# A change to a kernel

A Trainium2 kernel in Tile for eight cores. Each change is traced through the code before it is run; then its result is given, and at the end why.

## The inputs

From the reference program:

~~~python
D_MODEL = 1024
BATCH = 1
SEQ = 256
DEPTH = 2
CHUNK = 64
HEAD_DIM = 64
SWA_HEADS = 8
SWA_KV_HEADS = 2
SWA_WINDOW = 128
WINDOW_CHUNKS = SWA_WINDOW // CHUNK
NUM_BUCKETS = 32
MAX_DISTANCE = 128
GLA_HEADS = 4
GLA_DK = 64
GLA_DV = 128
GLA_GATE_RANK = 16
GLA_GATE_TAU = 16.0
CONV_CH = 512
CONV_K = 3
BRANCH_WIDTH = 512
N_BRANCH = 3
MEM_LEN = 256
X_HEADS = 4
X_HEAD_DIM = D_MODEL // X_HEADS
DENSE_FF = 2816
N_EXPERTS = 8
TOP_K = 2
EXPERT_FF = 3584
MOE_BLOCK = 128
N_DENSE = (DEPTH + 1) // 2
N_MOE = DEPTH // 2
LN_EPS = 1e-5
DEEPNORM_ALPHA = (2 * DEPTH) ** 0.25
DEEPNORM_BETA = (8 * DEPTH) ** -0.25
IN_SPLITS = [SWA_HEADS * HEAD_DIM, SWA_KV_HEADS * HEAD_DIM, SWA_KV_HEADS * HEAD_DIM,
             GLA_HEADS * GLA_DK, GLA_HEADS * GLA_DK, GLA_HEADS * GLA_DV, GLA_HEADS * GLA_DV, GLA_GATE_RANK,
             CONV_CH, CONV_CH, CONV_CH,
             N_BRANCH * D_MODEL]
D_IN = sum(IN_SPLITS)
kernel_name = 'hybrid_gated_swa_gla_conv_moe_deepnorm'
~~~

The reference program's inputs, by name, type and shape, before any split over the cores:

~~~text
x: bfloat16 [1, 256, 1024]
mem: bfloat16 [1, 256, 1024]
w_in: bfloat16 [2, 1024, 6928]
b_merge: bfloat16 [2, 3, 1024]
attn_sink: bfloat16 [2, 8]
rel_bias: bfloat16 [32, 8]
w_alpha2: bfloat16 [2, 16, 256]
b_alpha2: bfloat16 [2, 256]
gla_gain: bfloat16 [2, 512]
conv_w: bfloat16 [2, 3, 512]
w_branch: bfloat16 [2, 3, 512, 1024]
w_out: bfloat16 [2, 1024, 1024]
ln1_g: bfloat16 [2, 1024]
ln1_b: bfloat16 [2, 1024]
w_xq: bfloat16 [2, 1024, 1024]
w_xkv: bfloat16 [2, 1024, 2048]
w_xo: bfloat16 [2, 1024, 1024]
ln2_g: bfloat16 [2, 1024]
ln2_b: bfloat16 [2, 1024]
w_ff_gu: bfloat16 [1, 1024, 5632]
w_ff_d: bfloat16 [1, 2816, 1024]
w_router: bfloat16 [1, 1024, 8]
b_router: bfloat16 [1, 8]
w_e_gu: bfloat16 [1, 8, 1024, 7168]
w_e_d: bfloat16 [1, 8, 3584, 1024]
ln3_g: bfloat16 [2, 1024]
ln3_b: bfloat16 [2, 1024]
~~~

## The kernel

This version passes the check below. Parts that the changes do not touch are left out, as marked.

~~~python
import numpy as np
import ml_dtypes
import concourse.bass as bass
from concourse import mybir
BF = mybir.dt.bfloat16
F32 = mybir.dt.float32
AF = mybir.ActivationFunctionType
OP = mybir.AluOpType
AX = mybir.AxisListType
MESH = ("core_a", "core_b", "hbm")
ALLG = [list(range(8))]
ALPHA = float(4 ** 0.25)
EPS = 1e-5
NB = 88
PACE = 100
DBG = None
def input_shard_spec():
    return {
        "b_merge": (None, None, MESH),
        "attn_sink": (None, MESH),
        "rel_bias": (None, MESH),
        "w_alpha2": (None, None, ("core_a", "core_b")),
        "b_alpha2": (None, ("core_a", "core_b")),
        "gla_gain": (None, MESH),
        "conv_w": (None, None, MESH),
        "w_branch": (None, None, None, MESH),
        "w_xq": (None, None, ("core_a", "core_b")),
        "w_xo": (None, ("core_a", "core_b"), "hbm"),
        "w_ff_d": (None, MESH, None),
        "w_e_gu": (None, MESH, None, None),
        "w_e_d": (None, MESH, None, None),
    }
def _bucket_onehot():
    rel = np.arange(-127, 64)
    nb, max_exact = 16, 8
    ret = (rel > 0).astype(np.int32) * nb
    n = np.abs(rel)
    large = max_exact + (np.log(np.maximum(n, 1) / max_exact) / np.log(128 / max_exact)
                         * (nb - max_exact)).astype(np.int32)
    large = np.minimum(large, nb - 1)
    b = ret + np.where(n < max_exact, n, large)
    oh = np.zeros((32, 192), np.float32)
    oh[b, np.arange(191)] = 1.0
    return oh
def kernel(tc, ins, outs):
    nc = tc.nc
    V, S, G, T, D = nc.vector, nc.scalar, nc.gpsimd, nc.tensor, nc.sync
    out = outs[0]
    dbg = DBG
    def mm(o, l, r, start, stop, pos=None):
        T.matmul(o, lhsT=l, rhs=r, start=start, stop=stop, tile_position=pos)
    def act(o, i, f, bias=0.0, scale=1.0, acc=None):
        S.activation(o, i, f, bias=bias, scale=scale, accum_out=acc)
    def stt(o, a, s, b, op0, op1, acc=None):
        V.scalar_tensor_tensor(o, a, s, b, op0, op1, accum_out=acc)
    p128 = np.arange(128)
    c_ident = np.eye(128, dtype=np.float32)
    c_bones = (p128[:, None] % 32 == p128[None, :] % 32).astype(np.float32) / 1024.0
    c_U = ((p128[:, None] > p128[None, :]) & (p128[:, None] // 64 == p128[None, :] // 64)).astype(np.float32) / 16.0
    c_CI = np.zeros((128, 2), np.float32)
    c_CI[:64, 0] = 1 / 16.0
    c_CI[64:, 1] = 1 / 16.0
    c_iota = np.tile(np.arange(1, 129, dtype=np.float32)[None], (128, 1))
    c_E = np.zeros((128, 2, 128), np.float32)
    for sh in range(2):
        for p in range(128):
            c_E[p, sh, (2 * sh + p // 32 % 2) * 32 + p % 32] = 1.0
    c_bf = np.concatenate([c_ident, c_U, c_CI, np.ones((128, 64), np.float32), c_iota, c_E.reshape(128, 256)], 1).astype(ml_dtypes.bfloat16)
    c_lt = ((p128[:, None] < 32) & (p128[:, None] < (p128[None, :] % 32))).astype(np.float32)
    c_all = np.repeat((p128[:, None] < 32).astype(np.float32), 8, 1)
    c_rep = np.zeros((128, 128), np.float32)
    for t in range(32):
        c_rep[t, t::32] = 1.0
    c_f32 = np.concatenate([c_bones, c_lt, c_rep, c_ident, c_all], 1)
    d_bf = nc.inline_tensor(c_bf, name="cbf")
    d_f32 = nc.inline_tensor(c_f32, name="cf32")
    d_oh = nc.inline_tensor(_bucket_onehot().astype(ml_dtypes.bfloat16), name="coh")
    d_line = nc.dram_tensor("biasline", [64 * 192 + 64], BF)
    pid = D.partition_id()
    with tc.sbuf_pool(name="R1", bufs=1) as R1, \
# ... lines 81 to 85 left out
        def ps(dtype=F32):
            return pp.tile([128, 512 if dtype == F32 else 1024], dtype, name="bank", tag="bank")
        def st(shape, dtype, name, tag=None, bufs=1):
            return sb.tile(shape, dtype, name=name, tag=tag or name, bufs=bufs)
        cnts = {}
        tbo = {}
        tbn = [5 * 16384]
        def tb(shape, dtype, key, at=None):
            n = int(np.prod(shape[1:])) * (4 if dtype == F32 else 2)
            n = (n + 31) // 32 * 32
            if key not in tbo:
                if at is not None:
                    tbo[key] = tbo[at]
                else:
                    tbo[key] = tbn[0]
                    tbn[0] += n
                    assert tbn[0] <= 7 * 16384, (key, tbn[0])
            cnts[key] = cnts.get(key, -1) + 1
            return R1.tile(shape, dtype, name=f"{key}_{cnts[key]}", offset=tbo[key])
        d3o = {}
        d3n = [45056]
        def d3(shape, dtype, key):
            n = int(np.prod(shape[1:])) * (4 if dtype == F32 else 2)
            if key not in d3o:
                d3o[key] = d3n[0]
                d3n[0] += n
                assert d3n[0] <= 57344, (key, d3n[0])
            cnts[key] = cnts.get(key, -1) + 1
            return R2.tile(shape, dtype, name=f"{key}_{cnts[key]}", offset=d3o[key])
        S.preload_act_table_set("natural_log_exp_and_others")
        for key, n in (("rc", 4096), ("rab", 4096), ("wbr", 2048), ("wbc", 2048), ("wfd2", 2048)):
            tbo[key] = tbn[0]
            tbn[0] += n
        cbf = st([128, 706], BF, "cbf")
        cf = st([128, 520], F32, "cf")
        S.dma_start(out=cbf[:], in_=d_bf[:, :])
        ident, Umat, CI, ones64 = cbf[:, 0:128], cbf[:, 128:256], cbf[:, 256:258], cbf[:, 258:322]
        bones, ltm, rep, identf, allm = (cf[:, 0:128], cf[:, 128:256], cf[:, 256:384],
                                                 cf[:, 384:512], cf[:, 512:520])
        iota1 = cbf[:, 322:322 + NB]
        Esel = [cbf[:, 450:578], cbf[:, 578:706]]
        xtok = R1.tile([128, 2, 1024], BF, name="xtok", offset=0)
        for tt in range(2):
            S.dma_start(out=xtok[:, tt, :], in_=ins["x"][0, tt * 128:(tt + 1) * 128, :])
        xg = st([128, 256], BF, "xg")
        rb = st([32, 1], BF, "rb")
        oh = st([32, 192], BF, "oh")
        with nc.allow_non_contiguous_dma(reason="tiny parameter vectors"):
            S.dma_start(out=rb[:], in_=ins["rel_bias"][:, :])
        S.dma_start(out=oh[:], in_=d_oh[:, :])
        def ldw(o, i):
            D.dma_start(out=o, in_=i)
            D.nop(cycle_cnt=PACE)
        def load_win(l):
            W = R3.tile([128, 8, 1104], BF, name=f"win{l}", offset=0)
            src = ins["w_in"][l]
            def ld(c0, n, off):
                kk = 8 if n == 16 else 4 if n == 64 else 2
                for k in range(0, 8, kk):
                    ldw(W[:, k:k + kk, c0:c0 + n], src[k * 128:(k + kk) * 128, bass.ds(off, n)].rearrange("(k p) c -> p k c", p=128))
            p2 = pid // 2
            p4 = pid // 4
            ld(384, 64, 3344 + pid * 64)
            ld(448, 16, 2304)
            ld(0, 64, pid * 64)
            ld(64, 64, 512 + p4 * 64)
            ld(128, 64, 768 + p2 * 64)
            ld(192, 64, 1792 + pid * 64)
            ld(464, 64, 640 + p4 * 64)
            ld(528, 64, 1024 + p2 * 64)
            ld(592, 64, 1280 + pid * 64)
            ld(656, 64, 1280 + (p2 * 4 + 1 - pid) * 64)
            ld(256, 64, 2320 + pid * 64)
            ld(320, 64, 2832 + pid * 64)
            for i in range(3):
                ld(720 + 128 * i, 128, 3856 + 1024 * i + pid * 128)
            return W
        W0 = load_win(0)
        for g in range(4):
            D.dma_start(out=xg[32 * g:32 * g + 32, :], in_=ins["x"][0, bass.ds(pid * 32, 32), 256 * g:256 * g + 256])
        small = {}
        def load_small(name, shape, src, eng=None):
            t = st(shape, BF, name)
            (eng or G).dma_start(out=t[:], in_=src)
            small[name] = t
            return t
# ... lines 172 to 178 left out
        def load_ln(idx, eng):
            t = st([128, 2, 256], BF, f"lnc{idx}", tag="lnc", bufs=2)
            for j, nm in enumerate(("g", "b")):
                src = ins[f"ln{idx % 3 + 1}_{nm}"][idx // 3].rearrange("(g c) -> g c", g=4)
                eng.dma_start(out=t[:, j, :], in_=src.unsqueeze(1).to_broadcast([4, 32, 256]))
            return t
# ... lines 185 to 200 left out
        xr = st([128, 8, 2, 4, 32], BF, "xr0", tag="xr")
        for tt in range(2):
# ... lines 203 to 211 left out
        bl = ps()
        mm(bl[0:64, 0:192], rbb[:], oh[:], True, True)
        line = tb([64, 192], BF, "line", at="rab")
        V.tensor_copy(line[:], bl[0:64, 0:192])
        dl = d_line[:]
        S.dma_start(out=dl[0:64 * 192].rearrange("(p c) -> p c", p=64), in_=line[:])
        bias = st([128, 2, 128], BF, "bias")
        biasb = tb([64, 128], BF, "biasb", at="wbc")
        skew = dl[63:63 + 64 * 191].rearrange("(p c) -> p c", c=191)[:, 0:128]
        S.dma_start(out=biasb[:], in_=skew)
        for h in range(2):
            for c in range(2):
                V.tensor_copy(bias[64 * h:64 * h + 64, c, :], biasb[:])
        V.memset(bias[0:64, 0, 0:64], -1e30)
        def load_wbr(l):
            t = tb([128, 8, 128], BF, "wbr")
            tcw = tb([64, 8, 128], BF, "wbc")
            for i in range(3):
                dst = t[64 * i:64 * i + 64, :, :] if i < 2 else tcw[:]
                for r in range(0, 8, 4):
                    D.dma_start(out=dst[:, r:r + 4, :],
                                in_=ins["w_branch"][l, i, r * 64:r * 64 + 256].rearrange("(r p) c -> p r c", p=64))
            return t, tcw
        def load_wout(l):
            t = R2.tile([128, 8, 1024], BF, name=f"wout{l}", offset=l * 16384)
            for k in range(8):
                for h in range(2):
                    ldw(t[:, k, h * 512:h * 512 + 512], ins["w_out"][l, k * 128:k * 128 + 128, h * 512:h * 512 + 512])
            return t
        GU6 = 3 * 16384
        GU4 = 4 * 16384
        def fold_load(l):
            wk = R1.tile([128, 8, 256], BF, name=f"wk{l}", offset=GU6)
            wv = R1.tile([128, 8, 256], BF, name=f"wv{l}", offset=GU6 + 4096)
            wq = R1.tile([128, 8, 256], BF, name=f"wq{l}", offset=GU6 + 8192)
            wo = R1.tile([128, 2, 512], BF, name=f"wo{l}", offset=GU6 + 12288)
# ... lines 248 to 260 left out
        memT = R1.tile([128, 8, 256], BF, name="memT", offset=GU4)
        def mem_load():
            t = tb([128, 2, 1024], BF, "memt", at="rc")
            for h in range(2):
                D.dma_start(out=t[:, h, :], in_=ins["mem"][0, h * 128:h * 128 + 128, :])
            return t
        def mem_T(memt):
            for h in range(2):
                tp = ps(BF)
                for kt in range(8):
                    T.transpose(tp[:, kt * 128:kt * 128 + 128], memt[:, h, kt * 128:kt * 128 + 128], ident)
                (V.tensor_copy if h else S.copy)(memT[:, :, h * 128:h * 128 + 128], tp[:].rearrange("p (k m) -> p k m", k=8))
        def fold_tiles(l):
            o0 = GU4 + 4096
            kT = R1.tile([128, 2, 256], BF, name=f"kT{l}", offset=o0)
            vT = R1.tile([128, 2, 256], BF, name=f"vT{l}", offset=o0 + 1024)
            wqT = R1.tile([128, 2, 1024], BF, name=f"wqT{l}", offset=o0 + 2048)
            A = R2.tile([128, 8, 256], BF, name=f"A{l}", offset=32768 + l * 6144)
            B = R2.tile([128, 2, 512], BF, name=f"B{l}", offset=32768 + 4096 + l * 6144)
            return kT, vT, wqT, A, B
        def fold_kv(w, dst):
            b = ps()
            for db in range(2):
                for kt in range(8):
                    mm(b[:, db * 256:db * 256 + 256], w[:, kt, db * 128:db * 128 + 128], memT[:, kt, :], kt == 0, kt == 7)
            S.copy(dst[:].rearrange("p d m -> p (d m)"), b[:])
        def fold_qT(wq, wqT):
            for db in range(2):
                tq = ps(BF)
                for kt in range(8):
                    T.transpose(tq[:, kt * 128:kt * 128 + 128], wq[:, kt, db * 128:db * 128 + 128], ident)
                (V.tensor_copy if db else S.copy)(wqT[:, db, :], tq[:])
        def fold_A(A, wqT, kT):
            for hh in range(4):
                a = ps()
                for k in range(2):
                    kt = hh * 2 + k
                    for db in range(2):
                        mm(a[:, k * 256:k * 256 + 256], wqT[:, db, kt * 128:kt * 128 + 128], kT[:, db, :], db == 0, db == 1)
                (V.tensor_copy if hh % 2 else S.copy)(A[:, hh * 2:hh * 2 + 2, :].rearrange("p k m -> p (k m)"), a[:])
        def fold_B(B, vT, wo):
            for mh in range(2):
                a = ps()
                for db in range(2):
                    mm(a[:], vT[:, db, mh * 128:mh * 128 + 128], wo[:, db, :], db == 0, db == 1)
                (V.tensor_copy if mh else S.copy)(B[:, mh, :], a[:])
        def allgather(dst, src):
            with tc.collective(replica_groups=ALLG, shared_outs=[dst], sems=1) as cc:
                inc = cc.remote_dma_broadcast_einops(dst, src, remote_sem=cc.sems[0], repeat="R p f -> S p R f")
                cc.wait_inc(cc.sems[0], inc, acquire=[dst])
        def alltoall(dst, src, pat):
            with tc.collective(replica_groups=ALLG, shared_outs=[dst], sems=1) as cc:
                inc = cc.remote_dma_broadcast_einops(dst, src, remote_sem=cc.sems[0], rearrange=pat)
                cc.wait_inc(cc.sems[0], inc, acquire=[dst])
        def layer_norm(hps, xres, idx, need_f32=True):
            lnc = lncs[idx]
            r = st([128, 256], F32, "lr")
            stats = st([128, 2], F32, "lstats")
            stt(r[:], xres, ALPHA, hps, OP.mult, OP.add, acc=stats[:, 0:1])
            p = ps()
            act(p[:, 256:512], r[:], AF.Square, acc=stats[:, 1:2])
            mm(p[:, 0:2], bones, stats[:], True, True)
            mv = st([128, 2], F32, "lmv")
            V.tensor_copy(mv[:], p[:, 0:2])
            nv = st([128, 1], F32, "lnv")
            stt(nv[:], mv[:, 0:1], mv[:, 0:1], mv[:, 1:2], OP.mult, OP.subtract)
            lg = st([128, 1], F32, "llg")
            act(lg[:], nv[:], AF.Ln, bias=epst[:], scale=-1.0)
            rs = st([128, 1], F32, "lrs")
            act(rs[:], lg[:], AF.Exp, scale=-0.5)
            t = st([128, 256], F32, "lt")
            stt(t[:], r[:], mv[:, 0:1], lnc[:, 0, :], OP.subtract, OP.mult)
            xb = st([128, 256], BF, "xb")
            stt(xb[:], t[:], rs[:], lnc[:, 1, :], OP.mult, OP.add)
            xf = None
            if need_f32:
                xf = st([128, 256], F32, "xf", bufs=2)
                stt(xf[:], t[:], rs[:], lnc[:, 1, :], OP.mult, OP.add)
            if idx + 2 < 6:
                lncs[idx + 2] = load_ln(idx + 2, D)
            return xb, xf
        def transpose2(xb):
            tp = ps(BF)
            for h in range(2):
                T.transpose(tp[:, h * 128:h * 128 + 128], xb[:, h * 128:h * 128 + 128], ident)
            xT = st([128, 256], BF, "xT")
            S.copy(xT[:, 0:128], tp[:, 0:128])
            V.tensor_copy(xT[:, 128:256], tp[:, 128:256])
            return xT
        def sum8_psum(recv):
            p = ps()
            for r in range(8):
                mm(p[:, 0:256], ident, recv[:, r, :], r == 0, r == 7)
            return p
        def mixer(l, xr, W):
            tbo.setdefault("eg", None)
            if tbo["eg"] is None:
                tbo["eg"] = tbn[0]
                tbn[0] += 512
            def xk(kt):
                g, h = kt // 2, kt % 2
                return xr[:, :, h, g, :]
            def chm(c0, n):
                p = ps()
                for kt in range(8):
                    mm(p[0:n, 0:256], W[:, kt, c0:c0 + n], xk(kt), kt == 0, kt == 7)
                return p
            p3 = chm(384, 80)
            blr = tb([32, 256], BF, "blr")
            V.memset(blr[:], 1.0)
# ... lines 371 to 375 left out
            V.tensor_copy(q[:], p0[0:64, 0:256])
            S.copy(kp[:, 64:320], p0[64:128, 0:256])
            pz = ps()
            for tt in range(2):
                mm(pz[:, tt * 64:tt * 64 + 64], blr[0:17, tt * 128:tt * 128 + 128], wa[0:17, l, :], True, True)
            az = tb([128, 128], F32, "az")
            mz = tb([128, 128], F32, "mz", at="eg")
            V.tensor_scalar(mz[:], pz[:, 0:128], 0.0, 2.0, OP.min, OP.mult)
            V.tensor_tensor(az[:], mz[:], pz[:, 0:128], OP.subtract)
            act(az[:], az[:], AF.Exp)
            act(az[:], az[:], AF.Ln, bias=onet[:])
            la = tb([128, 2, 64], BF, "la")
            stt(la[:].rearrange("p a b -> p (a b)"), mz[:], 0.5, az[:], OP.mult, OP.subtract)
            p1 = chm(128, 128)
            gq = tb([64, 256], BF, "gq")
            psc = ps()
            for c in range(4):
                par, tt = c % 2, c // 2
                mm(psc[64 * par:64 * par + 64, tt * 128:tt * 128 + 128], q[:, c * 64:c * 64 + 64],
                   kp[:, c * 64:c * 64 + 128], True, True, pos=(0, 64 * par))
            ptok = [ps(), ps()]
            for tt in range(2):
                for kt in range(8):
                    for r in range(4):
                        mm(ptok[tt][32 * r:32 * r + 32, 0:256], xr[:, tt * 4 + r, kt % 2, kt // 2, :], W[:, kt, 464:720],
                           kt == 0, kt == 7, pos=(0, 32 * r))
            pg = ps()
            mm(pg[:, 0:128], Umat, la[:].rearrange("p a b -> p (a b)"), True, True)
            pd = ps()
            for tt in range(2):
                mm(pd[0:64, 2 * tt:2 * tt + 2], la[:, tt, :], CI, True, True)
            eg = tb([128, 128], F32, "eg")
            act(eg[:], pg[:, 0:128], AF.Exp)
            dec = tb([64, 4], F32, "dec")
            act(dec[:], pd[0:64, 0:4], AF.Exp)
            kh = tb([128, 2, 64], BF, "kh")
            gv = tb([128, 2, 128], BF, "gv")
            for tt in range(2):
                V.tensor_tensor(kh[:, tt, :], ptok[tt][:, 64:128], eg[:, tt * 64:tt * 64 + 64], OP.mult)
                S.copy(gv[:, tt, :], ptok[tt][:, 128:256])
            s = tb([128, 2, 128], F32, "s")
            stt(s[:].rearrange("p a b -> p (a b)"), psc[:, 0:256], 0.125, bias[:].rearrange("p a b -> p (a b)"), OP.mult, OP.add)
            mx = tb([128, 2], F32, "mx")
            V.reduce_max(mx[:], s[:], axis=AX.X)
# ... lines 420 to 441 left out
            ccs = tb([64, 256], F32, "ccs")
            S.copy(ccs[:], p2[64:128, 0:256])
            u = tb([64, 258], F32, "u")
            V.memset(u[:, 0:2], 0.0)
            V.tensor_tensor(u[:, 2:258], ccs[:], p3[0:64, 0:256], OP.mult)
            pu = [ps(), ps()]
            for c in range(4):
                par, tt = c % 2, c // 2
                mm(pu[par][0:64, tt * 128:tt * 128 + 128], kh[64 * par:64 * par + 64, tt, :],
                   gv[64 * par:64 * par + 64, tt, :], True, True, pos=(64 * par, 0))
            sf = tb([64, 4, 128], F32, "sf")
            sbf = tb([64, 4, 128], BF, "sbf")
            V.tensor_copy(sf[:, 0, :], pu[0][0:64, 0:128])
            for c in range(1, 4):
                par, tt = c % 2, c // 2
                stt(sf[:, c, :], sf[:, c - 1, :], dec[:, c:c + 1], pu[par][0:64, tt * 128:tt * 128 + 128], OP.mult, OP.add)
            for c in range(4):
                S.copy(sbf[:, c, :], sf[:, c, :])
            ac = tb([64, 256], F32, "ac")
            V.tensor_scalar(ac[:], u[:, 2:258], cw[:, l, 2:3], None, OP.mult)
            stt(ac[:], u[:, 1:257], cw[:, l, 1:2], ac[:], OP.mult, OP.add)
            stt(ac[:], u[:, 0:256], cw[:, l, 0:1], ac[:], OP.mult, OP.add)
            V.tensor_tensor(yc[:], ac[:], p2[0:64, 0:256], OP.mult)
            S.mul(gq[:], p1[0:64, 0:256], 0.125)
            eb = tb([64, 256], F32, "eb")
# ... lines 467 to 482 left out
            for c in range(4):
                par, tt = c % 2, c // 2
                if c == 0:
                    mm(po[0:64, 0:64], vs[64:128, 0, :], pT[64:128, 0, 0:64], True, True, pos=(64, 0))
                else:
                    v = vs[:, 1, :] if c == 2 else vt[:, tt, :]
                    mm(po[0:64, c * 64:c * 64 + 64], v, pT[:, tt, 64 * par:64 * par + 64], True, True)
            pog = ps()
            for c in range(3):
                mm(pog[:, c * 64:c * 64 + 64], sbf[:, c, :], gq[:, c * 64:c * 64 + 64], True, True)
            pgt1 = chm(720, 128)
            mm(pog[:, 192:256], sbf[:, 3, :], gq[:, 192:256], True, True)
            sq = tb([128, 256], BF, "sq")
            act(sq[:], pog[:, 0:256], AF.Square)
            pss = ps()
            mm(pss[0:64, 0:256], ones64, sq[:], True, True)
            rg = tb([64, 256], F32, "rg")
            act(rg[:], pss[0:64, 0:256], AF.Ln, scale=1.0 / 128.0, bias=epst[0:64, :])
# ... lines 501 to 503 left out
            V.tensor_tensor(yab[64:128, :], brs[:], rg[:], OP.mult)
            with tc.collective(replica_groups=ALLG, shared_outs=[rc[:], rab[:]], sems=2) as cc:
                i1 = cc.remote_dma_broadcast_einops(rc[:], yc[:], remote_sem=cc.sems[0], repeat="R p f -> S p R f")
                i2 = cc.remote_dma_broadcast_einops(rab[:], yab[:], remote_sem=cc.sems[1], repeat="R p f -> S p R f")
                cc.wait_inc(cc.sems[0], i1, acquire=[rc[:]])
                cc.wait_inc(cc.sems[1], i2, acquire=[rab[:]])
            pgt2 = chm(720 + 128, 128)
            for i, pgt in ((2, pgt0), (0, pgt1), (1, pgt2)):
                act(eg3[:, i, :], pgt[:, 0:256], AF.Exp, bias=nbm[:, l, i:i + 1], scale=-1.0)
                act(eg3[:, i, :], eg3[:, i, :], AF.Ln, bias=onet[:])
                act(eg3[:, i, :], eg3[:, i, :], AF.Exp, scale=-1.0)
            return rc, rab, eg3
        def merge(l, rc, rab, eg3, wbr, wbc, wout, fill=None):
            pc = ps()
            for r in range(8):
                mm(pc[:, 0:256], wbc[:, r, :], rc[:, r, :], r == 0, r == 7, pos=(0, 0))
            m = d3([128, 256], F32, "m")
            V.tensor_tensor(m[:], pc[:, 0:256], eg3[:, 2, :], OP.mult)
            pa, pb = ps(), ps()
            for r in range(8):
                mm(pa[:, 0:256], wbr[0:64, r, :], rab[0:64, r, :], r == 0, r == 7, pos=(0, 0))
                mm(pb[:, 0:256], wbr[64:128, r, :], rab[64:128, r, :], r == 0, r == 7, pos=(64, 0))
            ma = d3([128, 256], F32, "ma")
            mb = d3([128, 256], F32, "mb")
            V.tensor_tensor(ma[:], pa[:, 0:256], eg3[:, 0, :], OP.mult)
            V.tensor_tensor(mb[:], pb[:, 0:256], eg3[:, 1, :], OP.mult)
            V.tensor_tensor(m[:], m[:], ma[:], OP.add)
            mT = d3([128, 256], BF, "mT")
            V.tensor_tensor(mT[:], m[:], mb[:], OP.add)
            rm = st([128, 8, 32], BF, f"rm{l}", tag="rm")
            alltoall(rm[:], mT[:], "R p (S t) -> S p R t")
            if fill:
                fill()
            ph = ps()
            for k in range(8):
                for g in range(4):
                    mm(ph[32 * g:32 * g + 32, 0:256], rm[:, k, :], wout[:, k, g * 256:g * 256 + 256], k == 0, k == 7, pos=(0, 32 * g))
            return ph
        def gather_xT(xb, nm):
            xT = transpose2(xb)
            xr = st([128, 8, 2, 4, 32], BF, nm, tag="xr")
            allgather(xr[:].rearrange("p r h g t -> p r (h g t)"), xT[:])
            return xr
        def cross(l, xr, A, B, fill=None):
            psc = [ps(), ps()]
            for tt in range(2):
                for kt in range(8):
                    for r in range(4):
                        mm(psc[tt][32 * r:32 * r + 32, 0:256], xr[:, tt * 4 + r, kt % 2, kt // 2, :], A[:, kt, :],
                           kt == 0, kt == 7, pos=(0, 32 * r))
            nm = st([128, 2], F32, "xnm")
            dn = st([128, 2], F32, "xdn")
            p = d3([128, 2, 256], F32, "xp")
            pb = d3([128, 2, 256], BF, "xpb")
            pT = d3([128, 2, 256], BF, "xpT")
            for tt in range(2):
                V.reduce_max(nm[:, tt:tt + 1], psc[tt][:, 0:256], axis=AX.X)
                V.tensor_scalar(nm[:, tt:tt + 1], nm[:, tt:tt + 1], -1.0 / 16.0, None, OP.mult)
                act(p[:, tt, :], psc[tt][:, 0:256], AF.Exp, bias=nm[:, tt:tt + 1], scale=1.0 / 16.0, acc=dn[:, tt:tt + 1])
                V.reciprocal(dn[:, tt:tt + 1], dn[:, tt:tt + 1])
                V.tensor_scalar(pb[:, tt, :], p[:, tt, :], dn[:, tt:tt + 1], None, OP.mult)
                tp = ps(BF)
                for mh in range(2):
                    T.transpose(tp[:, mh * 128:mh * 128 + 128], pb[:, tt, mh * 128:mh * 128 + 128], ident)
                (V.tensor_copy if tt else S.copy)(pT[:, :, tt * 128:tt * 128 + 128], tp[:, 0:256].rearrange("p (a b) -> p a b", a=2))
            pS = tb([128, 8, 256], BF, f"pSx{l}", at="rc")
            for s2 in range(4):
                py = ps()
                for s1 in range(2):
                    sl = s2 * 2 + s1
                    for mh in range(2):
                        for g in range(2):
                            o = 64 * mh + 32 * g
                            mm(py[o:o + 32, s1 * 256:s1 * 256 + 256], pT[:, mh, sl * 32:sl * 32 + 32],
                               B[:, mh, g * 256:g * 256 + 256], True, True, pos=(0, o))
                (V.tensor_copy if s2 % 2 else S.copy)(pS[:, 2 * s2:2 * s2 + 2, :].rearrange("p a b -> p (a b)"), py[:])
            pR = tb([128, 8, 256], BF, f"pRx{l}", at="rab")
            alltoall(pR[:], pS[:], "R p S f -> S p R f")
            if fill:
                fill()
            ph = ps()
            for r in range(8):
                mm(ph[:, 0:256], Esel[r % 2], pR[:, r, :], r == 0, r == 7)
            return ph
# ... lines 588 to 590 left out
        D.dma_start(out=cf[:], in_=d_f32[:, :])
# ... lines 592 to 594 left out
        wfg = R1.tile([128, 8, 704], BF, name="wfg", offset=2 * 16384)
        wfd01 = R1.tile([128, 2, 1024], BF, name="wfd01", offset=2 * 16384 + 11264)
# ... lines 597 to 606 left out
        def load_gu(j):
            t = R1.tile([128, 8, 2, 512], BF, name=f"gu{j}", offset=j * 16384)
            for k in range(8):
                for u in range(2):
                    ldw(t[:, k, u, :], ins["w_e_gu"][0, 0, k * 128:k * 128 + 128, u * 3584 + j * 512:u * 3584 + j * 512 + 512])
            gu[j] = t
# ... lines 613 to 626 left out
        xr = gather_xT(x1b, "xrc0")
        fold_kv(fw0[1], vT0)
        fold_B(B0, vT0, fw0[3])
        def fill0():
            fold_kv(fw1[0], kT1)
        ph = cross(0, xr, A0, B0, fill0)
        fold_qT(fw1[2], wqT1)
        x2b, x2f = layer_norm(ph[:, 0:256], x1f[:], 1)
        xr1 = gather_xT(x2b, "xr1")
        fold_A(A1, wqT1, kT1)
        hT = tb([128, 3, 256], BF, "hT", at="sf")
        for j in range(3):
            n = 128 if j < 2 else 96
            pgu = [ps(), ps()]
            for u in range(2):
                for kt in range(8):
                    g, h = kt // 2, kt % 2
                    mm(pgu[u][0:n, 0:256], wfg[:, kt, u * 352 + j * 128:u * 352 + j * 128 + n], xr1[:, :, h, g, :], kt == 0, kt == 7)
            e = tb([128, 256], F32, f"ffe{j % 2}", at=("brs", "rg")[j % 2])
            act(e[0:n, :], pgu[0][0:n, 0:256], AF.Exp, scale=-1.0)
            act(e[0:n, :], e[0:n, :], AF.Ln, bias=onet[0:n, :])
            act(e[0:n, :], e[0:n, :], AF.Exp, scale=-1.0)
            V.tensor_tensor(e[0:n, :], pgu[0][0:n, 0:256], e[0:n, :], OP.mult)
            V.tensor_tensor(hT[0:n, j, :], e[0:n, :], pgu[1][0:n, 0:256], OP.mult)
        load_gu(2)
        pS = tb([128, 8, 256], BF, "pS0", at="rc")
        pds = [ps() for _ in range(4)]
        def ffd(o, sl, js):
            for j in js:
                n = 128 if j < 2 else 96
                for g in range(4):
                    mm(o[32 * g:32 * g + 32, :], hT[0:n, j, sl * 32:sl * 32 + 32],
                       wfdk[j][0:n, g * 256:g * 256 + 256], j == 0, j == 2, pos=(0, 32 * g))
# ... lines 660 to 669 left out
        pR = tb([128, 8, 256], BF, "pR0", at="rab")
# ... lines 671 to 675 left out
        xr2 = gather_xT(x3b, "xr2")
        load_gu(3)
        load_gu(4)
        mx1 = mixer(1, xr2, W1)
        ph = merge(1, *mx1, *wbr1, wout1)
        x1b, x1f = layer_norm(ph[:, 0:256], x3f[:], 3)
        ph = cross(1, gather_xT(x1b, "xrc1"), A1, B1)
        x2b, x2f = layer_norm(ph[:, 0:256], x1f[:], 4)
        load_gu(5)
        load_gu(6)
        wd = R2.tile([128, 28, 1024], BF, name="wd", offset=0)
        for k in range(28):
            for h in range(2):
                D.dma_start(out=wd[:, k, h * 512:h * 512 + 512], in_=ins["w_e_d"][0, 0, k * 128:k * 128 + 128, h * 512:h * 512 + 512])
        xm = st([128, 8, 256], BF, "xm", tag="xr")
        xTf = st([128, 256], F32, "xTf", tag="lr")
        tpf = ps()
# ... lines 693 to 696 left out
        for kt in range(8):
# ... lines 698 to 714 left out
        with tc.collective(replica_groups=ALLG, shared_outs=[xm[:], cwr[:]], sems=2) as cc:
            i1 = cc.remote_dma_broadcast_einops(xm[:], x2b[:], remote_sem=cc.sems[0], repeat="R p f -> S p R f")
            i2 = cc.remote_dma_broadcast_einops(cwr[:], comb[:], remote_sem=cc.sems[1], rearrange="R p S -> S p R")
            cc.wait_inc(cc.sems[1], i2, acquire=[cwr[:]])
            cc.wait_inc(cc.sems[0], i1, acquire=[xm[:]])
        prp = ps()
        mm(prp[:, 0:8], rep[0:32, :], cwr[:], True, True)
# ... lines 722 to 740 left out
        pS = R3.tile([128, 8, 256], BF, name="pS1", offset=12544)
        def expert_block(b, first):
            oh8 = R3.tile([128, 8, NB], BF, name=f"oh{b}", offset=0)
# ... lines 744 to 749 left out
            ohw = R3.tile([32, 8, NB], BF, name=f"ohw{b}", offset=2816)
            V.tensor_tensor(ohw[:], oh8[0:32, :, :], cwm[0:32, :].unsqueeze(2).to_broadcast([32, 8, NB]), OP.mult)
            xgT = R3.tile([128, 8, NB], BF, name=f"xgT{b}", offset=1408)
# ... lines 753 to 760 left out
            ohT = R3.tile([128, 8, 32], BF, name=f"ohT{b}", offset=4224)
# ... lines 762 to 765 left out
            hm = R3.tile([128, 28, NB], BF, name=f"hm{b}", offset=4736)
            for j in range(7):
# ... lines 768 to 772 left out
                e = R3.tile([128, 4 * NB], F32, name=f"moe_e{b}_{j}", offset=9664 + (j % 2) * 1408)
# ... lines 774 to 776 left out
                V.tensor_tensor(e[:], pgu[0][:, 0:4 * NB], e[:], OP.mult)
                V.tensor_tensor(hm[:, j * 4:j * 4 + 4, :].rearrange("p a b -> p (a b)"), e[:], pgu[1][:, 0:4 * NB], OP.mult)
            ysb = R3.tile([128, 1024], BF, name=f"ysb{b}", offset=0)
            py = [ps(), ps()]
            for k in range(28):
                for h in range(2):
                    mm(py[h][0:NB, :], hm[:, k, :], wd[:, k, h * 512:h * 512 + 512], k == 0, k == 27)
            S.copy(ysb[0:NB, 0:512], py[0][0:NB, :])
            V.tensor_copy(ysb[0:NB, 512:1024], py[1][0:NB, :])
            for s2 in range(4):
                p = ps()
# ... lines 788 to 796 left out
        pR = st([128, 8, 256], BF, "pR1")
        with tc.collective(replica_groups=ALLG, shared_outs=[pR[:]], sems=1) as cc:
# ... lines 799 to 804 left out
            inc = cc.remote_dma_broadcast_einops(pR[:], pS[:], remote_sem=cc.sems[0], rearrange="R p S f -> S p R f")
            cc.wait_inc(cc.sems[0], inc, acquire=[pR[:]])
        ph = sum8_psum(pR)
        x3b, _ = layer_norm(ph[:, 0:256], x2f[:], 5, need_f32=False)
# ... lines 809 to 817 left out
~~~

## The check

Each version is built for the chip and then run in the instruction-level simulator with its race detector on. The run must end, and the outputs must be finite and agree with the reference within bounds. A version can fail by a data race, a semaphore race, a deadlock, NaN or inf, wrong values, a read of memory that it has not written, or a refusal by the build. The simulator fills memory that was never written with NaN and refuses most reads of bytes that still belong to an earlier tile. Tile gives a tile its slot at its first write; tiles of one tag take their slots in the order in which the code first writes them, while other ready work may be reordered; a deadlock over slots is found when the kernel is built.

## Change 1, to the kernel above

~~~diff
--- before.py
+++ after.py
@@ -4,6 +4,7 @@
 from concourse import mybir
 BF = mybir.dt.bfloat16
 F32 = mybir.dt.float32
+F32R = mybir.dt.float32r
 AF = mybir.ActivationFunctionType
 OP = mybir.AluOpType
 AX = mybir.AxisListType
@@ -12,6 +13,7 @@
 ALPHA = float(4 ** 0.25)
 EPS = 1e-5
 NB = 88
+KO = (0, 2, 4, 6, 1, 3, 5, 7)
 PACE = 100
 DBG = None
 def input_shard_spec():
@@ -57,15 +59,15 @@
     c_ident = np.eye(128, dtype=np.float32)
     c_bones = (p128[:, None] % 32 == p128[None, :] % 32).astype(np.float32) / 1024.0
     c_U = ((p128[:, None] > p128[None, :]) & (p128[:, None] // 64 == p128[None, :] // 64)).astype(np.float32) / 16.0
-    c_CI = np.zeros((128, 2), np.float32)
-    c_CI[:64, 0] = 1 / 16.0
-    c_CI[64:, 1] = 1 / 16.0
+    c_U128 = (p128[:, None] > p128[None, :]).astype(np.float32) / 16.0
+    c_H = np.repeat((p128[:, None] < 64).astype(np.float32), 128, 1) / 16.0
+    c_O = np.full((128, 128), 1 / 16.0, np.float32)
     c_iota = np.tile(np.arange(1, 129, dtype=np.float32)[None], (128, 1))
     c_E = np.zeros((128, 2, 128), np.float32)
     for sh in range(2):
         for p in range(128):
             c_E[p, sh, (2 * sh + p // 32 % 2) * 32 + p % 32] = 1.0
-    c_bf = np.concatenate([c_ident, c_U, c_CI, np.ones((128, 64), np.float32), c_iota, c_E.reshape(128, 256)], 1).astype(ml_dtypes.bfloat16)
+    c_bf = np.concatenate([c_ident, c_U, c_U128, c_H, c_O, np.ones((128, 64), np.float32), c_iota, c_E.reshape(128, 256)], 1).astype(ml_dtypes.bfloat16)
     c_lt = ((p128[:, None] < 32) & (p128[:, None] < (p128[None, :] % 32))).astype(np.float32)
     c_all = np.repeat((p128[:, None] < 32).astype(np.float32), 8, 1)
     c_rep = np.zeros((128, 128), np.float32)
@@ -91,7 +93,7 @@
         tbo = {}
         tbn = [5 * 16384]
         def tb(shape, dtype, key, at=None):
-            n = int(np.prod(shape[1:])) * (4 if dtype == F32 else 2)
+            n = int(np.prod(shape[1:])) * (2 if dtype == BF else 4)
             n = (n + 31) // 32 * 32
             if key not in tbo:
                 if at is not None:
@@ -104,29 +106,33 @@
             return R1.tile(shape, dtype, name=f"{key}_{cnts[key]}", offset=tbo[key])
         d3o = {}
         d3n = [45056]
-        def d3(shape, dtype, key):
-            n = int(np.prod(shape[1:])) * (4 if dtype == F32 else 2)
+        def d3(shape, dtype, key, at=None):
+            n = int(np.prod(shape[1:])) * (2 if dtype == BF else 4)
+            if key not in d3o and at is not None:
+                d3o[key] = d3o[at]
             if key not in d3o:
                 d3o[key] = d3n[0]
                 d3n[0] += n
-                assert d3n[0] <= 57344, (key, d3n[0])
+                assert d3n[0] <= 56832, (key, d3n[0])
             cnts[key] = cnts.get(key, -1) + 1
             return R2.tile(shape, dtype, name=f"{key}_{cnts[key]}", offset=d3o[key])
         S.preload_act_table_set("natural_log_exp_and_others")
         for key, n in (("rc", 4096), ("rab", 4096), ("wbr", 2048), ("wbc", 2048), ("wfd2", 2048)):
             tbo[key] = tbn[0]
             tbn[0] += n
-        cbf = st([128, 706], BF, "cbf")
+        cbf = st([128, 1088], BF, "cbf")
         cf = st([128, 520], F32, "cf")
-        S.dma_start(out=cbf[:], in_=d_bf[:, :])
-        ident, Umat, CI, ones64 = cbf[:, 0:128], cbf[:, 128:256], cbf[:, 256:258], cbf[:, 258:322]
+        S.dma_start(out=cbf[:, 0:128], in_=d_bf[:, 0:128])
+        ident, Umat, U128, Hm, Om, ones64 = (cbf[:, 0:128], cbf[:, 128:256], cbf[:, 256:384], cbf[:, 384:512],
+                                             cbf[:, 512:640], cbf[:, 640:704])
         bones, ltm, rep, identf, allm = (cf[:, 0:128], cf[:, 128:256], cf[:, 256:384],
                                                  cf[:, 384:512], cf[:, 512:520])
-        iota1 = cbf[:, 322:322 + NB]
-        Esel = [cbf[:, 450:578], cbf[:, 578:706]]
+        iota1 = cbf[:, 704:704 + NB]
+        Esel = [cbf[:, 832:960], cbf[:, 960:1088]]
         xtok = R1.tile([128, 2, 1024], BF, name="xtok", offset=0)
         for tt in range(2):
             S.dma_start(out=xtok[:, tt, :], in_=ins["x"][0, tt * 128:(tt + 1) * 128, :])
+        S.dma_start(out=cbf[:, 128:1088], in_=d_bf[:, 128:1088])
         xg = st([128, 256], BF, "xg")
         rb = st([32, 1], BF, "rb")
         oh = st([32, 192], BF, "oh")
@@ -140,21 +146,21 @@
             W = R3.tile([128, 8, 1104], BF, name=f"win{l}", offset=0)
             src = ins["w_in"][l]
             def ld(c0, n, off):
-                kk = 8 if n == 16 else 4 if n == 64 else 2
+                kk = 8 if n == 16 or (l == 0 and n == 64) else 4 if n == 64 or l == 0 else 2
                 for k in range(0, 8, kk):
-                    ldw(W[:, k:k + kk, c0:c0 + n], src[k * 128:(k + kk) * 128, bass.ds(off, n)].rearrange("(k p) c -> p k c", p=128))
+                    D.dma_start(out=W[:, k:k + kk, c0:c0 + n], in_=src[k * 128:(k + kk) * 128, bass.ds(off, n)].rearrange("(k p) c -> p k c", p=128))
             p2 = pid // 2
             p4 = pid // 4
+            ld(448, 16, 2304)
             ld(384, 64, 3344 + pid * 64)
-            ld(448, 16, 2304)
             ld(0, 64, pid * 64)
             ld(64, 64, 512 + p4 * 64)
-            ld(128, 64, 768 + p2 * 64)
-            ld(192, 64, 1792 + pid * 64)
-            ld(464, 64, 640 + p4 * 64)
             ld(528, 64, 1024 + p2 * 64)
             ld(592, 64, 1280 + pid * 64)
             ld(656, 64, 1280 + (p2 * 4 + 1 - pid) * 64)
+            ld(464, 64, 640 + p4 * 64)
+            ld(128, 64, 768 + p2 * 64)
+            ld(192, 64, 1792 + pid * 64)
             ld(256, 64, 2320 + pid * 64)
             ld(320, 64, 2832 + pid * 64)
             for i in range(3):
@@ -215,7 +221,7 @@
         V.tensor_copy(line[:], bl[0:64, 0:192])
         dl = d_line[:]
         S.dma_start(out=dl[0:64 * 192].rearrange("(p c) -> p c", p=64), in_=line[:])
-        bias = st([128, 2, 128], BF, "bias")
+        bias = R2.tile([128, 2, 128], BF, name="bias", offset=56832)
         biasb = tb([64, 128], BF, "biasb", at="wbc")
         skew = dl[63:63 + 64 * 191].rearrange("(p c) -> p c", c=191)[:, 0:128]
         S.dma_start(out=biasb[:], in_=skew)
@@ -320,16 +326,14 @@
             p = ps()
             act(p[:, 256:512], r[:], AF.Square, acc=stats[:, 1:2])
             mm(p[:, 0:2], bones, stats[:], True, True)
-            mv = st([128, 2], F32, "lmv")
-            V.tensor_copy(mv[:], p[:, 0:2])
             nv = st([128, 1], F32, "lnv")
-            stt(nv[:], mv[:, 0:1], mv[:, 0:1], mv[:, 1:2], OP.mult, OP.subtract)
+            V.tensor_scalar(nv[:], p[:, 0:1], p[:, 0:1], p[:, 1:2], OP.mult, OP.subtract)
             lg = st([128, 1], F32, "llg")
             act(lg[:], nv[:], AF.Ln, bias=epst[:], scale=-1.0)
             rs = st([128, 1], F32, "lrs")
             act(rs[:], lg[:], AF.Exp, scale=-0.5)
             t = st([128, 256], F32, "lt")
-            stt(t[:], r[:], mv[:, 0:1], lnc[:, 0, :], OP.subtract, OP.mult)
+            stt(t[:], r[:], p[:, 0:1], lnc[:, 0, :], OP.subtract, OP.mult)
             xb = st([128, 256], BF, "xb")
             stt(xb[:], t[:], rs[:], lnc[:, 1, :], OP.mult, OP.add)
             xf = None
@@ -353,16 +357,12 @@
                 mm(p[:, 0:256], ident, recv[:, r, :], r == 0, r == 7)
             return p
         def mixer(l, xr, W):
-            tbo.setdefault("eg", None)
-            if tbo["eg"] is None:
-                tbo["eg"] = tbn[0]
-                tbn[0] += 512
             def xk(kt):
                 g, h = kt // 2, kt % 2
                 return xr[:, :, h, g, :]
             def chm(c0, n):
                 p = ps()
-                for kt in range(8):
+                for kt in KO:
                     mm(p[0:n, 0:256], W[:, kt, c0:c0 + n], xk(kt), kt == 0, kt == 7)
                 return p
             p3 = chm(384, 80)
@@ -379,15 +379,13 @@
             for tt in range(2):
                 mm(pz[:, tt * 64:tt * 64 + 64], blr[0:17, tt * 128:tt * 128 + 128], wa[0:17, l, :], True, True)
             az = tb([128, 128], F32, "az")
-            mz = tb([128, 128], F32, "mz", at="eg")
+            mz = tb([128, 128], F32, "mz")
             V.tensor_scalar(mz[:], pz[:, 0:128], 0.0, 2.0, OP.min, OP.mult)
             V.tensor_tensor(az[:], mz[:], pz[:, 0:128], OP.subtract)
             act(az[:], az[:], AF.Exp)
             act(az[:], az[:], AF.Ln, bias=onet[:])
             la = tb([128, 2, 64], BF, "la")
             stt(la[:].rearrange("p a b -> p (a b)"), mz[:], 0.5, az[:], OP.mult, OP.subtract)
-            p1 = chm(128, 128)
-            gq = tb([64, 256], BF, "gq")
             psc = ps()
             for c in range(4):
                 par, tt = c % 2, c // 2
@@ -399,20 +397,25 @@
                     for r in range(4):
                         mm(ptok[tt][32 * r:32 * r + 32, 0:256], xr[:, tt * 4 + r, kt % 2, kt // 2, :], W[:, kt, 464:720],
                            kt == 0, kt == 7, pos=(0, 32 * r))
+            p1 = chm(128, 128)
+            gq = tb([64, 256], F32R, "gq")
             pg = ps()
-            mm(pg[:, 0:128], Umat, la[:].rearrange("p a b -> p (a b)"), True, True)
-            pd = ps()
+            laf = la[:].rearrange("p a b -> p (a b)")
+            pgv = pg[:, 0:512].rearrange("p (a b) -> p a b", b=64)
+            mm(pgv[:, 0:5:4, :], Umat, la[:], True, True)
+            mm(pgv[:, 1:6:4, :], U128, la[:], True, True)
+            for blk, ones in ((2, Hm), (3, Om)):
+                mm(pgv[:, blk, :], U128, la[:, 0, :], True, False)
+                mm(pgv[:, blk, :], ones, la[:, 1, :], False, True)
+            eg = tb([128, 6, 64], F32, "eg")
+            act(eg[:].rearrange("p a b -> p (a b)"), pg[:, 0:384], AF.Exp)
+            kh = d3([128, 6, 64], F32R, "kh")
+            gv = d3([128, 2, 128], F32R, "gv")
             for tt in range(2):
-                mm(pd[0:64, 2 * tt:2 * tt + 2], la[:, tt, :], CI, True, True)
-            eg = tb([128, 128], F32, "eg")
-            act(eg[:], pg[:, 0:128], AF.Exp)
-            dec = tb([64, 4], F32, "dec")
-            act(dec[:], pd[0:64, 0:4], AF.Exp)
-            kh = tb([128, 2, 64], BF, "kh")
-            gv = tb([128, 2, 128], BF, "gv")
-            for tt in range(2):
-                V.tensor_tensor(kh[:, tt, :], ptok[tt][:, 64:128], eg[:, tt * 64:tt * 64 + 64], OP.mult)
                 S.copy(gv[:, tt, :], ptok[tt][:, 128:256])
+            for tt, b0, b1 in ((0, 0, 4), (1, 4, 6)):
+                V.tensor_tensor(kh[:, b0:b1, :], eg[:, b0:b1, :],
+                                ptok[tt][:, 64:128].unsqueeze(1).to_broadcast([128, b1 - b0, 64]), OP.mult)
             s = tb([128, 2, 128], F32, "s")
             stt(s[:].rearrange("p a b -> p (a b)"), psc[:, 0:256], 0.125, bias[:].rearrange("p a b -> p (a b)"), OP.mult, OP.add)
             mx = tb([128, 2], F32, "mx")
@@ -444,19 +447,13 @@
             u = tb([64, 258], F32, "u")
             V.memset(u[:, 0:2], 0.0)
             V.tensor_tensor(u[:, 2:258], ccs[:], p3[0:64, 0:256], OP.mult)
-            pu = [ps(), ps()]
-            for c in range(4):
-                par, tt = c % 2, c // 2
-                mm(pu[par][0:64, tt * 128:tt * 128 + 128], kh[64 * par:64 * par + 64, tt, :],
-                   gv[64 * par:64 * par + 64, tt, :], True, True, pos=(64 * par, 0))
-            sf = tb([64, 4, 128], F32, "sf")
-            sbf = tb([64, 4, 128], BF, "sbf")
-            V.tensor_copy(sf[:, 0, :], pu[0][0:64, 0:128])
-            for c in range(1, 4):
-                par, tt = c % 2, c // 2
-                stt(sf[:, c, :], sf[:, c - 1, :], dec[:, c:c + 1], pu[par][0:64, tt * 128:tt * 128 + 128], OP.mult, OP.add)
-            for c in range(4):
-                S.copy(sbf[:, c, :], sf[:, c, :])
+            pu = ps()
+            for c, terms in enumerate((((0, 0, 64),), ((1, 0, 128),), ((2, 0, 128), (4, 1, 64)), ((3, 0, 128), (5, 1, 128)))):
+                for i, (blk, tt, n) in enumerate(terms):
+                    mm(pu[0:64, c * 128:c * 128 + 128], kh[0:n, blk, :], gv[0:n, tt, :], i == 0, i == len(terms) - 1)
+            sbf = d3([64, 4, 128], F32R, "sbf")
+            S.copy(sbf[:, 0:2, :].rearrange("p a b -> p (a b)"), pu[0:64, 0:256])
+            V.tensor_copy(sbf[:, 2:4, :].rearrange("p a b -> p (a b)"), pu[0:64, 256:512])
             ac = tb([64, 256], F32, "ac")
             V.tensor_scalar(ac[:], u[:, 2:258], cw[:, l, 2:3], None, OP.mult)
             stt(ac[:], u[:, 1:257], cw[:, l, 1:2], ac[:], OP.mult, OP.add)
@@ -488,10 +485,8 @@
                     v = vs[:, 1, :] if c == 2 else vt[:, tt, :]
                     mm(po[0:64, c * 64:c * 64 + 64], v, pT[:, tt, 64 * par:64 * par + 64], True, True)
             pog = ps()
-            for c in range(3):
+            for c in range(4):
                 mm(pog[:, c * 64:c * 64 + 64], sbf[:, c, :], gq[:, c * 64:c * 64 + 64], True, True)
-            pgt1 = chm(720, 128)
-            mm(pog[:, 192:256], sbf[:, 3, :], gq[:, 192:256], True, True)
             sq = tb([128, 256], BF, "sq")
             act(sq[:], pog[:, 0:256], AF.Square)
             pss = ps()
@@ -507,6 +502,7 @@
                 i2 = cc.remote_dma_broadcast_einops(rab[:], yab[:], remote_sem=cc.sems[1], repeat="R p f -> S p R f")
                 cc.wait_inc(cc.sems[0], i1, acquire=[rc[:]])
                 cc.wait_inc(cc.sems[1], i2, acquire=[rab[:]])
+            pgt1 = chm(720, 128)
             pgt2 = chm(720 + 128, 128)
             for i, pgt in ((2, pgt0), (0, pgt1), (1, pgt2)):
                 act(eg3[:, i, :], pgt[:, 0:256], AF.Exp, bias=nbm[:, l, i:i + 1], scale=-1.0)
@@ -540,22 +536,31 @@
                     mm(ph[32 * g:32 * g + 32, 0:256], rm[:, k, :], wout[:, k, g * 256:g * 256 + 256], k == 0, k == 7, pos=(0, 32 * g))
             return ph
         def gather_xT(xb, nm):
-            xT = transpose2(xb)
             xr = st([128, 8, 2, 4, 32], BF, nm, tag="xr")
-            allgather(xr[:].rearrange("p r h g t -> p r (h g t)"), xT[:])
+            xT = st([128, 256], BF, "xT")
+            tp = ps(BF)
+            with tc.collective(replica_groups=ALLG, shared_outs=[xr[:]], sems=2) as cc:
+                incs = []
+                for h in range(2):
+                    T.transpose(tp[:, h * 128:h * 128 + 128], xb[:, h * 128:h * 128 + 128], ident)
+                    (V.tensor_copy if h else S.copy)(xT[:, h * 128:h * 128 + 128], tp[:, h * 128:h * 128 + 128])
+                    incs.append(cc.remote_dma_broadcast_einops(xr[:, :, h, :, :].rearrange("p r g t -> p r (g t)"), xT[:, h * 128:h * 128 + 128],
+                                                               remote_sem=cc.sems[h], repeat="R p f -> S p R f"))
+                for h in range(2):
+                    cc.wait_inc(cc.sems[h], incs[h], acquire=[xr[:, :, h, :, :]])
             return xr
         def cross(l, xr, A, B, fill=None):
             psc = [ps(), ps()]
             for tt in range(2):
-                for kt in range(8):
+                for kt in KO:
                     for r in range(4):
                         mm(psc[tt][32 * r:32 * r + 32, 0:256], xr[:, tt * 4 + r, kt % 2, kt // 2, :], A[:, kt, :],
                            kt == 0, kt == 7, pos=(0, 32 * r))
             nm = st([128, 2], F32, "xnm")
             dn = st([128, 2], F32, "xdn")
-            p = d3([128, 2, 256], F32, "xp")
-            pb = d3([128, 2, 256], BF, "xpb")
-            pT = d3([128, 2, 256], BF, "xpT")
+            p = d3([128, 2, 256], F32, "xp", at="sbf")
+            pb = d3([128, 2, 256], BF, "xpb", at="gv")
+            pT = d3([128, 2, 256], BF, "xpT", at="kh")
             for tt in range(2):
                 V.reduce_max(nm[:, tt:tt + 1], psc[tt][:, 0:256], axis=AX.X)
                 V.tensor_scalar(nm[:, tt:tt + 1], nm[:, tt:tt + 1], -1.0 / 16.0, None, OP.mult)
@@ -566,7 +571,7 @@
                 for mh in range(2):
                     T.transpose(tp[:, mh * 128:mh * 128 + 128], pb[:, tt, mh * 128:mh * 128 + 128], ident)
                 (V.tensor_copy if tt else S.copy)(pT[:, :, tt * 128:tt * 128 + 128], tp[:, 0:256].rearrange("p (a b) -> p a b", a=2))
-            pS = tb([128, 8, 256], BF, f"pSx{l}", at="rc")
+            pS = R3.tile([128, 8, 256], BF, name="pSx1", offset=0) if l else tb([128, 8, 256], BF, f"pSx{l}", at="rc")
             for s2 in range(4):
                 py = ps()
                 for s1 in range(2):
@@ -577,7 +582,7 @@
                             mm(py[o:o + 32, s1 * 256:s1 * 256 + 256], pT[:, mh, sl * 32:sl * 32 + 32],
                                B[:, mh, g * 256:g * 256 + 256], True, True, pos=(0, o))
                 (V.tensor_copy if s2 % 2 else S.copy)(pS[:, 2 * s2:2 * s2 + 2, :].rearrange("p a b -> p (a b)"), py[:])
-            pR = tb([128, 8, 256], BF, f"pRx{l}", at="rab")
+            pR = R3.tile([128, 8, 256], BF, name="pRx1", offset=4096) if l else tb([128, 8, 256], BF, f"pRx{l}", at="rab")
             alltoall(pR[:], pS[:], "R p S f -> S p R f")
             if fill:
                 fill()
@@ -634,12 +639,12 @@
         x2b, x2f = layer_norm(ph[:, 0:256], x1f[:], 1)
         xr1 = gather_xT(x2b, "xr1")
         fold_A(A1, wqT1, kT1)
-        hT = tb([128, 3, 256], BF, "hT", at="sf")
+        hT = tb([128, 3, 256], BF, "hT", at="eg")
         for j in range(3):
             n = 128 if j < 2 else 96
             pgu = [ps(), ps()]
             for u in range(2):
-                for kt in range(8):
+                for kt in KO:
                     g, h = kt // 2, kt % 2
                     mm(pgu[u][0:n, 0:256], wfg[:, kt, u * 352 + j * 128:u * 352 + j * 128 + n], xr1[:, :, h, g, :], kt == 0, kt == 7)
             e = tb([128, 256], F32, f"ffe{j % 2}", at=("brs", "rg")[j % 2])
@@ -679,14 +684,19 @@
         mx1 = mixer(1, xr2, W1)
         ph = merge(1, *mx1, *wbr1, wout1)
         x1b, x1f = layer_norm(ph[:, 0:256], x3f[:], 3)
+        load_gu(5)
+        load_gu(6)
+        wdk = [None] * 28
+        def load_wd(nm, k0, k1, off):
+            t = R2.tile([128, k1 - k0, 1024], BF, name=nm, offset=off)
+            for k in range(k0, k1):
+                wdk[k] = t[:, k - k0, :]
+                for h in range(2):
+                    D.dma_start(out=wdk[k][:, h * 512:h * 512 + 512], in_=ins["w_e_d"][0, 0, k * 128:k * 128 + 128, h * 512:h * 512 + 512])
+        load_wd("wda", 0, 16, 0)
         ph = cross(1, gather_xT(x1b, "xrc1"), A1, B1)
         x2b, x2f = layer_norm(ph[:, 0:256], x1f[:], 4)
-        load_gu(5)
-        load_gu(6)
-        wd = R2.tile([128, 28, 1024], BF, name="wd", offset=0)
-        for k in range(28):
-            for h in range(2):
-                D.dma_start(out=wd[:, k, h * 512:h * 512 + 512], in_=ins["w_e_d"][0, 0, k * 128:k * 128 + 128, h * 512:h * 512 + 512])
+        load_wd("wdb", 16, 28, 32768)
         xm = st([128, 8, 256], BF, "xm", tag="xr")
         xTf = st([128, 256], F32, "xTf", tag="lr")
         tpf = ps()
@@ -780,7 +790,7 @@
             py = [ps(), ps()]
             for k in range(28):
                 for h in range(2):
-                    mm(py[h][0:NB, :], hm[:, k, :], wd[:, k, h * 512:h * 512 + 512], k == 0, k == 27)
+                    mm(py[h][0:NB, :], hm[:, k, :], wdk[k][:, h * 512:h * 512 + 512], k == 0, k == 27)
             S.copy(ysb[0:NB, 0:512], py[0][0:NB, :])
             V.tensor_copy(ysb[0:NB, 512:1024], py[1][0:NB, :])
             for s2 in range(4):
~~~

### Trace

1. The hunks in order.
 - `F32R` and `KO` are added.
 - `c_CI` goes; `c_U128`, `c_H` and `c_O` join `c_bf`, now 1088 columns, loaded by two DMAs.
 - `tb` and `d3` count 4 bytes for any dtype but `BF`; `d3` gains `at` and the limit 56832; `bias` moves to R2 at 56832.
 - `load_win` drops the pacing nop and regroups and reorders its DMAs.
 - `layer_norm` reads its moments from PSUM, with no `lmv`.
 - The mixer gets six decay blocks, one `pu` bank, `F32R` tiles, and a later `p1` and `pgt1`.
 - `gather_xT` sends halves on two semaphores.
 - `cross` aliases `xp`, `xpb` and `xpT`, and for l=1 uses R3.
 - `hT` sits at `eg`; `gu5`, `gu6` and `wda` load earlier; `wd` becomes `wda` and `wdb`.

2. Constants. The columns end at 128 (identity), 256 (U), 384 (U128), 512 (H), 640 (O), 704 (ones), 832 (iota) and 1088 (E). The slices `640:704`, `704:704 + NB`, `832:960` and `960:1088` agree. Is every column written? The DMAs cover 0:128 and 128:1088, both into tile `cbf`, so a reader of either part has a tracked writer.

3. `KO` runs 0,2,4,6,1,3,5,7. Start is `kt == 0` (first trip) and stop is `kt == 7` (last trip). A middle trip, kt=6 then 1, accumulates. In `cross` each r has its own 32-partition quadrant, so r=1's start does not clear r=0's written bits; the Trainium skill's PSUM page limits the clear to the written quadrants of the bank.

4. `load_win`. For l=0 and n=64, kk=8 gives one trip; n=128 gives k=0 and 4; l=1 keeps kk=4 and 2. All eight k slices are still covered, and the same twelve `ld` ranges plus three of 128 fill columns 0 to 1104. The removed nop carried no wait, and readers depend on the DMA itself.

5. `layer_norm`. `V.tensor_scalar(nv[:], p[:, 0:1], p[:, 0:1], p[:, 1:2], ...)` gives mean²−E[x²], the same sign as before, and `scale=-1.0` follows. Are three PSUM operands legal on VectorE? Only one is a tensor input; the skill's PSUM page says pointer scalars do not count towards the limit of one. Both scalars are fp32. `t` takes `r` and `lnc` from SBUF and a PSUM scalar. `mm(p[:, 0:2], bones, ...)` writes those bytes before both reads.

6. Decay blocks. `pgv[:, 0:5:4, :]` is blocks 0 and 4, and `1:6:4` is blocks 1 and 5; `la[:]` supplies [128,2,64], matching each output of 2×64. Block 2 is U128·la0 + H·la1: the decay after a token within tile 0 plus chunk 2's total. Block 3 adds all of tile 1. Do the starts damage one another in this one bank? Each start clears bits, not data. Blocks 0, 4, 1 and 5 are finished in one matmul each; block 2's accumulate directly follows its start, then block 3's pair. No group is open when another starts. Exp reads columns 0:384, all written.

7. State. `kh` blocks 0..3 use `ptok[0]` and 4..5 use `ptok[1]`, with shapes [128,4,64] and [128,2,64]; one input is SBUF, one PSUM.
 - c=0 takes block 0 over partitions 0:64.
 - c=1 takes block 1 over 128.
 - c=2 takes block 2 over 128 plus block 4 over 64.
 - c=3 takes block 3 plus block 5.
 The old recursion `sf[c-1]*dec + pu` unrolls to exactly these sums. `pu` holds 4×128 fp32 = 2048 bytes, one bank, and its groups close in turn. Both operands in each `pu` and `pog` product are `F32R`: `kh` with `gv`, `sbf` with `gq`. All four are written under that dtype by VectorE or ScalarE, and `pos` is absent, with start partition 0 throughout.

8. Banks. `pd` and one `pu` tile disappear. At `pg` the tiles possibly still live are `p3`, `psc`, two `ptok`, `p1` and `pg`, six. `pgt1` after the collective reads only `W` and `xr`, so it adds no wait on a peer. The allocations between (lines 420 to 441, 467 to 482) are left out.

9. Space. In `tb`: `gq` +512, `eg` +1024, `mz` +512; `dec` −32, `kh` −256, `gv` −512, `sf` −2048, `sbf` −1024; net −1824. `hT` is 1536 bytes, exactly `eg`. In `d3` the visible keys are 1536+1024+2048+1024+1024+1024+512 = 8192 of 11776; left-out keys decide the rest. `xp` 2048 fits `sbf`, `xpb` 1024 fits `gv`, `xpT` 1024 fits `kh`'s 1536. Pool `sb` gains 764 (`cbf`) and loses 512 (`bias`) and the small `lmv`: about 200 bytes, and its total cannot be formed because load lines are left out. That stays open as a small risk.

10. `gather_xT`. h=0: transpose to tp[:,0:128], ScalarE copy, send to `xr[:, :, 0]` on sems[0]; h=1: VectorE copy, sems[1]. Could TensorE's second transpose collide with the first copy on the bank? Both are accesses to one tile `tp`, whose same-bank pairs across engines Tile serializes. Could one semaphore be satisfied by the other half? Each half has its own semaphore, and `acquire` names its own h slice; the two waits cover all of `xr`. Readers with kt%2=0 need only h=0.

11. Early loads. `gu5` and `gu6` occupy 81920 to 114688, all of the `tb` area. Who still uses `tb` after them? `cross(1)` formerly put `pS` and `pR` there; now `R3.tile(... offset=0)` and `offset=4096` stand over `win1`, whose last reader is mixer(1). Remote writes into pRx1 go through `shared_outs`, which ties them to this core's release. `rc`, `rab`, `eg3` and `wbr1` end in merge(1), before the load. `cross` otherwise uses `st` and `d3`. Can queue D block something that its own wait needs? `gu5` waits on merge(1) only, and `lncs[5]` was queued earlier, in `layer_norm` 3; no cycle appears.

12. `wda` is 16×2048 = 32768 bytes over both `wout`, dead after merge(1). `wdb` is 24576 bytes from 32768 to 57344, over A1, B1, `d3` and `bias`; it is issued after `cross(1)` and held by their releases. `wdk` has all 28 entries set before `expert_block` runs; the printed product uses `wdk[k]`. Parts of the rest of `expert_block` are left out.

13. Weighing. No printed line yields a fault. The riskiest new access is the early `gu5`/`gu6` write over the scratch area, closed by moving pSx1 and pRx1 into R3. What remains is hidden space in `sb` or `d3`, or a builder rule on `F32R` operands, either of which would be a refusal. The forecast is a pass.

Verdict before the run: it passes the check (chance of passing: 79 in 100).

### Result

The version passed the check.

## Why change 1 passed

A near version deadlocked:

~~~text
concourse.bass_interp.DeadlockException: Deadlock detected!
Tile wdb_1987 (needed by I-2020, InstDMACopy from kernel.py::690) is waiting for a slot of tag 'offset=32768 bytes=24576 bufs=1 align_bytes=32' of pool 'R2' (bufs=1); live tiles on the bytes of that tag's free slots: B1_608.
If tiles on the same bytes must be live at the same time, give one of them other bytes, for example with offset= or a larger ring window.
Core 0, ins I-2021, InstDMACopy from kernel.py::690 deadlocked waiting for instruction I-2020, InstDMACopy from kernel.py::690 to start in instruction I-2021
[cut]
~~~

From that version to this one (the hunks that bear on the fault; 7 others are left out):

~~~diff
--- before.py
+++ after.py
@@ -684,11 +687,15 @@
         load_gu(5)
         load_gu(6)
-        wds = [R2.tile([128, 16, 1024], BF, name="wda", offset=0), R2.tile([128, 12, 1024], BF, name="wdb", offset=32768)]
-        wdk = [wds[k // 16][:, k % 16, :] for k in range(28)]
-        for k in range(28):
-            for h in range(2):
-                D.dma_start(out=wdk[k][:, h * 512:h * 512 + 512], in_=ins["w_e_d"][0, 0, k * 128:k * 128 + 128, h * 512:h * 512 + 512])
+        wdk = [None] * 28
+        def load_wd(nm, k0, k1, off):
+            t = R2.tile([128, k1 - k0, 1024], BF, name=nm, offset=off)
+            for k in range(k0, k1):
+                wdk[k] = t[:, k - k0, :]
+                for h in range(2):
+                    D.dma_start(out=wdk[k][:, h * 512:h * 512 + 512], in_=ins["w_e_d"][0, 0, k * 128:k * 128 + 128, h * 512:h * 512 + 512])
+        load_wd("wda", 0, 16, 0)
         ph = cross(1, gather_xT(x1b, "xrc1"), A1, B1)
         x2b, x2f = layer_norm(ph[:, 0:256], x1f[:], 4)
+        load_wd("wdb", 16, 28, 32768)
         xm = st([128, 8, 256], BF, "xm", tag="xr")
         xTf = st([128, 256], F32, "xTf", tag="lr")
~~~

The easiest place to break was the expert weight load beside `cross(1, gather_xT(x1b, "xrc1"), A1, B1)`. Tile `wdb` takes R2 bytes 32768 to 57344. `B1` lies at 32768+4096+6144 = 43008 to 45056, and the `d3` scratch starts at 45056, so both are on wdb's bytes.

The near version wrote all 28 slices before that `cross`. Its message says `wdb_1987`, needed by I-2020, waits for a slot while `B1_608` is live, and I-2021 waits for I-2020. B1's last reads, in `B[:, mh, g * 256:g * 256 + 256]`, stand in `cross`, after that load. They need `pT`, which needs `xp` and `xpb`: `d3` tiles on wdb's bytes, first written after it in code order. Likely, then, each side held the other; the message is cut and names only B1.

Here `load_wd("wda", 0, 16, 0)` stays early, on 0 to 32768, the `wout` bytes whose last reads are in merge(1). `load_wd("wdb", 16, 28, 32768)` follows `cross` and `layer_norm`, so the reads that free B1 and the scratch come first. That slots are given at the first write, and for tiles of one tag in code order, comes from the check's text; that this order likely holds here between `wdb` and the `d3` tiles on its bytes is inferred; the waiting tile comes from the message.

On a chip. No chip run of this version is shown, and a pass in the simulator leaves that open.

The trace in hindsight. The forecast was right. Step 12 decided it: wda over dead `wout`, and wdb "issued after `cross(1)` and held by their releases". It did not follow what an earlier wdb would cause. Step 13 instead ranked the `gu5`/`gu6` load as the riskiest access; the near run points to wdb. Recounted and agreeing: net −1824 bytes in `tb`, 8192 of 11776 in `d3`, 1536 for `hT`. The pass settles step 9's space doubt and step 13's `F32R` doubt for the build. Steps 8, 9 and 12 touched left-out lines and said so. In step 11, that `shared_outs` ties remote writes to this core's release is builder behaviour not printed.

To carry over. When a weight load is moved ahead of a phase, compare the new tile's byte range with every tile that the phase still reads or first writes; where it meets one that the phase first writes, split the load or give the phase's tiles other bytes.
